# A change to a kernel

A Trainium2 kernel in raw Bass. Each change is traced through the code before it is run; then its result is given, and at the end why.

## The inputs

From the reference program:

~~~python
D_MODEL = 1024
BATCH = 1
SEQ = 1024
DEPTH = 2
GRID_W = 64
CTX_LEN = 256
N_EVEN = (DEPTH + 1) // 2
N_ODD = DEPTH // 2
EPS = 1e-6
ROPE_BASE = 10000.0
BLOCK = 128
F_GROUPS = 4
F_GROUP_DIM = 128
F_WIDTH = F_GROUPS * F_GROUP_DIM
MLA_HEADS = 8
MLA_NOPE = 64
MLA_ROPE = 32
MLA_V = 64
MLA_Q_RANK = 384
MLA_KV_RANK = 256
MLA_WIDTH = MLA_HEADS * MLA_V
MLA_SCALE = 1.0 / math.sqrt(MLA_NOPE + MLA_ROPE)
EVEN_SPLITS = (F_WIDTH, F_WIDTH, MLA_Q_RANK, MLA_KV_RANK, MLA_ROPE, MLA_WIDTH)
EVEN_IN = sum(EVEN_SPLITS)
KV_COL0 = 2 * F_WIDTH + MLA_Q_RANK
KV_COL1 = KV_COL0 + MLA_KV_RANK + MLA_ROPE
EVEN_OUT = F_WIDTH + MLA_WIDTH
GQA_HEADS = 16
GQA_KV_HEADS = 4
GQA_GROUP = GQA_HEADS // GQA_KV_HEADS
GQA_HEAD_DIM = 64
WINDOW = 128
GQA_Q = GQA_HEADS * GQA_HEAD_DIM
GQA_KV = GQA_KV_HEADS * GQA_HEAD_DIM
GQA_WIDTH = GQA_Q
GQA_SCALE = 1.0 / math.sqrt(GQA_HEAD_DIM)
ODD_SPLITS = (GQA_Q, GQA_KV, GQA_KV, GQA_WIDTH)
ODD_IN = sum(ODD_SPLITS)
N_EVEN_2 = (DEPTH + 1) // 2
def setup_inputs(seed=0):
    out = dict(first_inputs(seed))
    for name, value in second_inputs(seed + 1).items():
        if name != "x":
            out[name + "_2"] = value
    return out
def setup_inputs(seed=0):
    import zlib
    import numpy as np
    out = dict(_drawn_inputs(seed))
    spreads = {}
    factors = {'norm_g': 7.305,
     'e_q_norm': 8.0,
     'e_kv_norm': 8.0,
     'o_sink': 8.0,
     'lru_b_a_2': 64.0,
     'lru_b_x_2': 49.539}
    for name, (base, spread) in spreads.items():
        noise = np.random.default_rng([zlib.crc32(name.encode()), seed]).standard_normal(out[name].shape)
        drawn = base * np.exp(spread * noise) if base else spread * noise
        out[name] = __import__('jax').numpy.asarray(drawn.astype(out[name].dtype))
    for name, factor in factors.items():
        out[name] = (out[name] * factor).astype(out[name].dtype)
    return out
~~~

## The kernel

This version passes the check below. Parts that the changes do not touch are left out, as marked.

~~~python
from contextlib import ExitStack
import math
import numpy as np
import concourse.bass as bass
from concourse import mybir
F32 = mybir.dt.float32
F32R = mybir.dt.float32r
BF16 = mybir.dt.bfloat16
U32 = mybir.dt.uint32
ALU = mybir.AluOpType
ACT = mybir.ActivationFunctionType
AX_X = mybir.AxisListType.X
P = 128
D = 1024
KT = D // P
S = 1024
CTX = 256
NL, NCT = S // P, CTX // P
NT = NL + NCT
COLS = S + CTX
# ... lines 21 to 30 left out
SH, SD = 8, 64
S_SCALE = SD ** -0.5
HH = 4
LRU_AFTER = (2, 5, 8, 11)
LEVELS = 7
# ... lines 36 to 47 left out
NCB = 266
CS_WIN, CS_STRICT, NCS = 0, 256, 384
TAB = 1024
def shape_constants():
    f = np.float32
    i = np.arange(P)
    base, stage = np.zeros((P, NCB), f), np.zeros((P, NCS), f)
# ... lines 55 to 84 left out
    for m in range(LEVELS):
        size = P >> m
# ... lines 87 to 102 left out
        self.own, self.ins, self.sem = own, ins, None
    def then_inc(self, sem, n):
        self.ins.then_inc(sem, n)
        self.own.count[sem.name] = self.own.count.get(sem.name, 0) + n
        self.sem, self.at = sem, self.own.count[sem.name]
        return self
# ... lines 109 to 120 left out
def build(nc, A, out):
    with ExitStack() as ctx:
# ... lines 123 to 132 left out
        HT = sb("HT", [P, KT * COLS])
# ... lines 134 to 140 left out
        MOD = sb("MOD", [P, 2, 24, 2])
        ASC = sb("ASC", [P, 2, KT, 2])
# ... lines 143 to 150 left out
        def work(off, n):
            return WORK[:, off:off + n]
# ... lines 153 to 155 left out
        GB = [work(6144, 1024), work(7168, 1024)]
# ... lines 157 to 176 left out
        ev = {"act": sem("act_evicted"), "dve": sem("dve_evicted")}
        act_step = sem("act_step")
# ... lines 179 to 182 left out
        s_ready = sem("s_ready")
        p_ready = sem("p_ready")
        s_free = sem("s_free")
        dve_to_pe = sem("dve_to_pe")
# ... lines 187 to 199 left out
        decay_ready = sem("decay_ready")
        logs_ready = sem("logs_ready")
        units, by_index, n_by = {}, [], {"act": 0, "dve": 0}
        ring = {"size": BANKS, "next": 0}
        last_in_bank = [None] * BANKS
        def bank_is_free(pe, bank):
            if last_in_bank[bank] is not None:
                by, n = last_in_bank[bank]
                pe.wait_ge(ev[by], n)
# ... lines 209 to 212 left out
        def open_unit(pe, key, by):
            assert key not in units, key
            bank = ring["next"]
            ring["next"] = (bank + 1) % ring["size"]
            n_by[by] += 1
            bank_is_free(pe, bank)
            units[key] = (len(by_index), by, n_by[by], bank)
            by_index.append(key)
            last_in_bank[bank] = (by, n_by[by])
            return PS[:, bank * 512:(bank + 1) * 512]
# ... lines 223 to 226 left out
        def take(eng, key, by):
            assert units[key][1] == by, (key, by)
            return view(eng, key)
        def pe_read(eng, key):
            eng.wait_ge(unit_ready, units[key][0] + 1)
        def landed(eng, *keys):
            for key in keys:
                _, b, n, _ = units[key]
                eng.wait_ge(ev[b], n)
# ... lines 236 to 260 left out
        for name, c0 in (("g_gate0", 1536), ("g_gate1", 2048), ("g_kv", 1024), ("g_q0", 0), ("g_q1", 512)):
# ... lines 262 to 264 left out
        for name, c0 in (("r_gate", 1024), ("r_qk", 0), ("r_v", 512), ("s_gate", 3072), ("s_q", 1536),
                         ("s_k", 2048), ("s_v", 2560)):
# ... lines 267 to 269 left out
        for name, c0 in (("l_x", 2048), ("l_gate", 2560), ("h_gate", 1536), ("h_f", 512), ("h_q", 0), ("h_i", 1024)):
# ... lines 271 to 301 left out
        stick = Att("stick", [(t, h) for t in range(NL) for h in range(SH)],
                    len(mla.jobs) + len(gqa.jobs), 1024, 3, 3)
        def n_keys(att, t):
            if att is mla:
                return CTX if t < NCT else COLS
            if att is gqa:
                return CTX + P * (min(t + 2, NL) - max(t - 1, 0))
            return P * (t + 1)
        def score_at(att, j):
            o = att.bank0 * 512 + (j % att.bufs) * att.wide
            return PS[:, o:o + att.wide]
# ... lines 313 to 320 left out
        mla.P = [work(3840, 1280), work(5120, 1280)]
        mla.PT = [work(6400, 1280), work(15616, 1280)]
        mla.O = [work(16896, 512), work(17408, 512)]
        gqa.P = [work(11776, 640), work(12416, 640)]
        gqa.PT = [work(13056, 640), work(13696, 640)]
        gqa.O = [work(14336, 1024), work(15360, 1024)]
        stick.P = [HT[:, 2048:3072], HT[:, 3072:4096]]
        stick.PT = [HT[:, 4096:5120], HT[:, 5120:6144]]
        stick.O = [HT[:, 8192:8704], HT[:, 8704:9216]]
# ... lines 330 to 333 left out
        QN = work(12800, 768)
# ... lines 335 to 340 left out
        KT1 = HT[:, :].rearrange("p (h c) -> p h c", h=MH)
# ... lines 342 to 364 left out
        SQT = work(5888, 4096).rearrange("p (k c) -> p k c", k=4)
        SKT = work(9984, 4096).rearrange("p (k c) -> p k c", k=4)
        SV = work(14080, 4096).rearrange("p (t n) -> p t n", t=NL)
        SA = [HT[:, 0:1024], HT[:, 1024:2048]]
        SR, SSP = [HT[:, 6144:7168], HT[:, 9216:10240]], HT[:, 7168:8192]
        HQ = work(0, 4096).rearrange("p (t h c) -> p t h c", t=NL, h=HH)
        HB = work(4096, 4096).rearrange("p (t h c) -> p t h c", t=NL, h=HH)
        HV = work(8192, 4096).rearrange("p (t n) -> p t n", t=NL)
        LXW = S + CONV - 1
        LX = work(12288, LT * LXW).rearrange("p (k c) -> p k c", k=LT)
        XC = work(0, 4096).rearrange("p (k c) -> p k c", k=LT)
        LR = [work(8192, 1024), work(9216, 1024)]
        LTH, LM = work(10240, 1024), work(11264, 1024)
# ... lines 378 to 386 stand in the diff
        HON = HT[:, 9216:9728]
        HJ = HT[:, 9728:9856]
        NS = LEVELS + 2
        GW = TABL[:, :].rearrange("p (g c) -> p g c", g=8)
        def heads4(ap, n=4):
            return ap.rearrange("p (h c) -> p h c", h=n)
        block = ctx.enter_context(nc.Block())
        @block.tensor
        def _(pe):
            mm = nc.tensor.matmul
# ... lines 397 to 403 left out
            def project_t(key, w, f, c0, c1, by, k_rows=KT, src=None, m=P):
                bank = open_unit(pe, key, by)
# ... lines 406 to 410 left out
            def project_n(key, t, w, f0, f1, by, k_rows=KT, src=None):
                bank = open_unit(pe, key, by)
# ... lines 413 to 417 left out
            def transposes(key, ins_, by, m=P):
                bank = open_unit(pe, key, by)
# ... lines 420 to 427 left out
            bank = open_unit(pe, "vc", "dve")
# ... lines 429 to 500 left out
            def attention(att, q_ready, operands, values, prep):
                J = len(att.jobs)
                set_ring(pe, att.bank0)
                for j in range(att.steps):
                    if j < J:
                        t, h = att.jobs[j]
                        if h == 0:
                            q_ready(t)
                        if att is stick:
                            if j >= att.bufs:
                                pe.wait_ge(s_free, j - att.bufs + 1)
                        elif j >= att.bufs:
                            pe.wait_ge(p_ready, att.base + j - att.bufs + 1)
                        operands(j, t, h, score_at(att, j)).then_inc(s_ready, 1)
                        prep(t, h)
                    jj = j - att.lag - 2
                    if 0 <= jj < J:
                        t, h = att.jobs[jj]
                        n = n_keys(att, t) // P
                        for k in range((n + 3) // 4):
                            landed(pe, ("pt", att.name, jj, k))
                        bank = open_unit(pe, ("pv", att.name, jj), "dve")
                        for q in range(n):
                            last = mm(bank[:, 0:64], att.PT[jj % 2][:, q * P:(q + 1) * P], values(t, h, q),
                                      start=q == 0, stop=q == n - 1)
                        finish_unit(last)
                    jj = j - att.lag - 1
                    if 0 <= jj < J:
                        t, h = att.jobs[jj]
                        pe.wait_ge(p_ready, att.base + jj + 1)
                        n = n_keys(att, t) // P
                        for k, q in enumerate(range(0, n, 4)):
                            transposes(("pt", att.name, jj, k),
                                       [att.P[jj % 2][:, (q + r) * P:(q + r + 1) * P] for r in range(min(4, n - q))],
                                       "act" if k % 2 == 0 else "dve")
                    jj = j - att.lag - 3
                    if 0 <= jj < J and (jj == J - 1 or att.jobs[jj + 1][1] == 0):
                        t, _ = att.jobs[jj]
                        landed(pe, ("pv", att.name, jj))
                        o = att.O[t % 2]
                        for k in range(o.shape[1] // 512):
                            transposes(("ot", att.name, t, k), [o[:, (4 * k + r) * P:(4 * k + r + 1) * P] for r in range(4)], "dve")
                set_ring(pe, BANKS)
# ... lines 544 to 792 left out
            def stick_scores(j, t, h, sc):
# ... lines 794 to 798 left out
                mm(sc[:, c:c + P], q, SKT[r:r + 64, h // 2, c:c + P], start=True, stop=False)
                return mm(sc[:, c:c + P], ID_BF, STRICT_BF, start=False, stop=True)
            for name in ("s_q", "s_k"):
# ... lines 802 to 806 left out
            attention(stick, lambda t: None, stick_scores, lambda t, h, q: SV[:, q, h * SD:(h + 1) * SD],
                      lambda t, h: None)
            for t in range(NL):
                landed(pe, ("ot", "stick", t, 0))
            pe.sem_inc(layer_done, 1)
            boundary(3, "r_out")
            def lru_gates(ct):
                pe.wait_ge(gw_in, 16 * 16)
                pe.wait_ge(dve_to_pe, 4 + ct)
                for gate in range(2):
                    for half in range(2):
                        bank = open_unit(pe, ("lg", ct, gate, half), "act")
# ... lines 819 to 831 left out
            w = weights(pe, "h_i")
            for t in range(NL):
                project_n(("hv", t), t + NCT, w, 0, 512, "act" if t % 2 else "dve")
            pe.wait_ge(unit_ready, len(by_index))
            end_chunk("h_i")
            pe.sem_inc(layer_done, 1)
            def hg_level(t, m):
                if m == LEVELS:
                    if t == 0:
                        pe.wait_ge(dve_to_pe, 8)
# ... lines 842 to 850 stand in the diff
            def hg_out(t):
                pe.wait_ge(dve_to_pe, 8 + (t + 1) * (LEVELS + 1))
                transposes(("hkn", t), [HKD[:, h * P:(h + 1) * P] for h in range(HH)], "act")
                for m in range(LEVELS + 1):
                    landed(pe, ("hl", t, m))
                if t:
                    landed(pe, ("hkv", t - 1))
                bank = open_unit(pe, ("ho", t), "dve")
                for h in range(HH):
                    last = mm(bank[:, h * P:(h + 1) * P], HAT[t % 2][:, h * P:(h + 1) * P], HV[:, t, h * P:(h + 1) * P],
# ... lines 861 to 864 left out
            def hg_state(t):
                landed(pe, ("hkn", t))
                bank = open_unit(pe, ("hkv", t), "dve")
# ... lines 868 to 872 left out
            for t in range(NL + 1):
                after = {1: hg_out, 2: hg_state, 3: lambda t: (landed(pe, ("ho", t)), head_pairs_out("h", t, HON))}
                if t < NL:
                    hg_level(t, LEVELS)
                for m in range(LEVELS):
# ... lines 878 to 885 left out
        def _(act):
# ... lines 887 to 889 left out
            def link(ins):
                ins.then_inc(act_step, 1)
            def from_dve():
                got[0] += 1
                act.wait_ge(to_act, got[0])
            def give(ins):
                ins.then_inc(to_dve, 1)
# ... lines 897 to 923 left out
            def x_evict(b, i):
                c = slice(i * P, (i + 1) * P)
                bank = take(act, ("xt", b, i, 0), "act")
                for q in range(4):
                    if b < 2:
                        j = 0 if i >= NCT else 1
                        ins = f(HTv[:, q, c], bank[:, q * P:(q + 1) * P], ACT.Identity,
                                scale=ASC[:, b, q, j:j + 1], bias=MOD[:, b, q, j:j + 1])
# ... lines 932 to 934 left out
                ins.then_inc(ev["act"], 1)
            def y_rows(b, i):
                n = bound_at[b, i]
                for half in range(2):
                    bank = take(act, ("y", b, i, half), "act")
                    f(JUNK[:, 0:512], bank, ACT.Square, accum_out=SM[:, 4 + half:5 + half])
                    f(YB[n % 2][:, half * 512:(half + 1) * 512], bank, ACT.Copy).then_inc(ev["act"], 1)
                from_dve()
                give(f(SM[:, 7:8], SM[:, 6:7], ACT.Sqrt, scale=1.0 / D, bias=EPSC[:, :]))
            def boundary(b):
                tiles = [i for bb, i in bounds if bb == b]
                def high_parts(i):
                    c = slice(i * P, (i + 1) * P)
                    f(HTR[:, :, c], MIXT[:, :, c], ACT.Copy).then_inc(mix_high, 1)
                if b:
                    act.wait_ge(layer_done, closes[b])
                    high_parts(tiles[0])
                    for half in range(2):
                        w = weights(act, f"{out_chunks[b]}{half}")
                        for k in range(KT):
                            f(WHI[half][:, k, :], w[:, k, :], ACT.Copy).then_inc(w_high, 1)
# ... lines 956 to 970 left out
            def silu_gate(name, kt0, groups):
                for c0, c1 in groups:
                    for q in range(4):
                        bank = take(act, (name, q, c0), "act")
                        f(MIXT[:, kt0 + q, c0:c1], bank[:, 0:c1 - c0], ACT.Silu).then_inc(ev["act"], 1)
            def copy_unit(key, dst, n, rows=P):
                bank = take(act, key, "act")
                f(dst, bank[0:rows, 0:n] if len(dst.shape) == 2 else bank[0:rows, 0:n].rearrange("p (h c) -> p h c", h=dst.shape[1]),
                  ACT.Copy).then_inc(ev["act"], 1)
            def attention(att, logs, weigh, prep):
                J = len(att.jobs)
                for j in range(att.steps):
                    jj = j - att.lag
                    if 0 <= jj < J:
                        if jj >= 2:
                            pe_read(act, ("pt", att.name, jj - 2, (n_keys(att, att.jobs[jj - 2][0]) - 1) // 512))
                        weigh(jj)
                    if j < J:
                        prep(*att.jobs[j])
                    if logs and 0 <= j - 1 < J:
                        logs(j - 1)
                    jj = j - att.lag - 1
                    if 0 <= jj < J:
                        n = n_keys(att, att.jobs[jj][0])
                        for k, c in enumerate(range(0, n, 512)):
                            if k % 2 == 0:
                                m = min(512, n - c)
                                copy_unit(("pt", att.name, jj, k), att.PT[jj % 2][:, c:c + m], m)
# ... lines 999 to 1014 left out
            for n, (tag, ka) in enumerate([("l", k) for k in range(NL)] + [("c", k) for k in range(NCT)]):
# ... lines 1016 to 1018 left out
                for gp in range(2):
                    bank = take(act, ("fp", tag, ka, gp), "act")
                    f(FP[n % 2][:, 2 * gp:2 * gp + 2, :, :].rearrange("p g r c -> p (g r c)"), bank, ACT.Copy).then_inc(ev["act"], 1)
            for n in range(NT + 1):
# ... lines 1023 to 1027 left out
                if n:
# ... lines 1029 to 1031 left out
                    bank = take(act, ("kvt", t), "act")
                    f(KVAT[:, :, c], bank[:, 0:256].rearrange("p (k c) -> p k c", k=2), ACT.Copy)
                    f(KPT[64:96, c], bank[64:96, 256:384], ACT.Copy).then_inc(ev["act"], 1)
            for h in range(1, MH, 2):
                for c0, c1 in TG:
                    copy_unit(("kt", h, c0), KT1[0:64, h, c0:c1], c1 - c0, rows=64)
            for t in range(1, NT, 2):
                copy_unit(("vm", t), VM[:, t, :], 512)
            def mla_qt(t):
                for half in range(2):
                    copy_unit(("qt", t, half), QT1[t % 2][0:M_QK, 4 * half:4 * half + 4, :], 512, rows=M_QK)
            mla_qt(0)
            attention(mla, None, softmax(mla, M_SCALE), lambda t, h: mla_qt(t + 1) if t + 1 < NT and h == 4 else None)
# ... lines 1045 to 1048 left out
            for n in range(NT):
                copy_unit(("gkt", n), KT2[:, :, n * P:(n + 1) * P], 512)
            def gqa_qt(t):
                for half in range(2):
                    copy_unit(("gqt", t, half), QT2[t % 2][:, 4 * half:4 * half + 4, :], 512)
            gqa_qt(0)
            attention(gqa, None, softmax(gqa, G_SCALE), lambda t, h: gqa_qt(t + 1) if t + 1 < NL and h == 8 else None)
# ... lines 1056 to 1058 left out
            def head_rms(key, junk):
# ... lines 1060 to 1062 left out
                link(ins)
                give(f(SM[:, 36:40], SM[:, 32:36], ACT.Sqrt, scale=1.0 / P, bias=EPSC[:, :]))
            act.wait_ge(rt_zero, 1)
            for t in range(NL + 1):
                if t < NL:
                    copy_unit(("rv", t), VR[t % 2], 512)
                    bank = take(act, ("rt", t), "act")
                    f(RKT, bank[:, 256:512].rearrange("p (a c) -> p a c", a=2), ACT.Copy)
                    for r in range(2):
                        ins = f(RT[t % 2][64 * r:64 * r + 64, r::2, :],
                                bank[64 * r:64 * r + 64, 0:256].rearrange("p (a c) -> p a c", a=2), ACT.Copy)
                    ins.then_inc(ev["act"], 1)
# ... lines 1075 to 1092 stand in the diff
                act.wait_ge(s_free, j + 1)
                f(stick.P[j % 2][:, 0:n], SR[j % 2][:, 0:n], ACT.Exp).then_inc(p_ready, 1)
            nc.scalar.preload_act_table_set(EXP_AND_LN)
            attention(stick, stick_a, stick_b, lambda t, h: None)
            boundary(3)
            act.wait_ge(stream_out, 4)
            for c0, c1 in TGL:
                for q in (1, 3):
                    copy_unit(("l_x", q, c0), LX[:, q, c0 - CTX + 3:c1 - CTX + 3], 512)
            from_dve()
            nc.scalar.preload_act_table_set(EXP_AND_LN)
            f(SM[:, 44:48], SM[:, 40:44], ACT.Exp)
            f(SM[:, 44:48], SM[:, 44:48], ACT.Ln, bias=1.0)
            give(f(SM[:, 60:64], SM[:, 56:60], ACT.Exp))
            from_dve()
            give(f(SM[:, 72:76], SM[:, 68:72], ACT.Ln))
            def lru_gates(ct):
                if ct >= 2:
                    act.wait_ge(lru_done, ct - 1)
                for gate in range(2):
                    b0 = VB["b_a" if gate == 0 else "b_x"] + ct
                    for half in range(2):
                        bank = take(act, ("lg", ct, gate, half), "act")
                        dst = LR[ct % 2][:, half * 512:half * 512 + 512] if gate == 0 else LX[:, ct, half * 512:half * 512 + 512]
                        f(dst, bank, ACT.Sigmoid, bias=VC[:, b0:b0 + 1]).then_inc(ev["act"], 1)
                f(LTH, LR[ct % 2], ACT.Tanh, scale=SM[:, 52 + ct:53 + ct])
                give(f(LR[ct % 2], LR[ct % 2], ACT.Exp, scale=SM[:, 48 + ct:49 + ct]))
            for n, name in enumerate(("l_gate", "h_gate")):
                for g, (c0, c1) in enumerate(TGL):
                    for q in range(4):
                        u = 8 * n + 4 * g + q
                        bank = take(act, (name, q, c0), "act")
                        f(MIXT[:, 4 - 4 * n + q, c0:c1], bank[:, 0:c1 - c0], ACT.Silu).then_inc(ev["act"], 1)
                        if u in LRU_AFTER:
                            lru_gates(LRU_AFTER.index(u))
                        if u - 1 in LRU_AFTER:
                            from_dve()
                            give(f(LM, LM, ACT.Sqrt))
            def by_tiles(name, dst, q, g, c0):
                bank = take(act, (name, q, c0), "act")
                f(dst[:, 4 * g:4 * g + 4, q, :], bank.rearrange("p (t c) -> p t c", t=4), ACT.Copy).then_inc(ev["act"], 1)
# ... lines 1134 to 1138 left out
            for u in range(2 * NL):
                if u % 2:
                    if u < NL:
                        by_tiles("h_q", HQ, u % 4, u // 4, TGL[u // 4][0])
                    else:
                        copy_unit(("hv", u - NL), HV[:, u - NL, :], 512)
                h, r = divmod(u, 4)
                if r == 0:
                    from_dve()
                    f(HA, HA, ACT.Exp)
                    give(f(HL_, HA, ACT.Ln, bias=1.0))
                if r == 2:
                    from_dve()
                    give(f(HK[:, :, h, :], HTT, ACT.Exp, bias=SM[:, 72 + h:73 + h]))
            for t in range(NL + 1):
                for s in range(NS):
                    n = t * NS + s
# ... lines 1156 to 1161 stand in the diff
                        copy_unit(("hkn", t - 1), HKN, 512)
                        head_rms(("ho", t - 1), HJ)
            boundary(4)
        @block.vector
        def _(dve):
            class v:
                order = InOrder(dve, dve_step)
                memset = order.op(nc.vector.memset)
                tensor_copy = order.op(nc.vector.tensor_copy)
                tensor_tensor = order.op(nc.vector.tensor_tensor)
# ... lines 1172 to 1178 left out
            def link(ins):
                ins.then_inc(dve_step, 1)
# ... lines 1181 to 1183 left out
            def give(ins):
                ins.then_inc(to_act, 1)
            def tell_pe(ins):
                ins.then_inc(dve_to_pe, 1)
            dve.wait_ge(const_in, 48)
            link(v.memset(ONES[:, :], 1.0))
# ... lines 1190 to 1192 left out
            link(v.tensor_copy(STRICT_BF, STAGE[:, CS_STRICT:CS_STRICT + P]))
            bank = take(dve, "vc", "dve")
            v.tensor_copy(VC[:, 0:NVA], bank[:, 0:NVA])
            v.tensor_copy(VC[:, 128:128 + NVB], bank[:, 128:128 + NVB]).then_inc(ev["dve"], 1)
            dve.wait_ge(ev["dve"], 1)
            def modulation(l):
                for m in range(7):
                    if m < 6:
                        if m >= 2:
                            pe_read(dve, ("modt", l, m - 2))
                        bank = take(dve, ("mod", l, m), "dve")
                        v.tensor_copy(MROW[0:2, (m % 2) * 512:(m % 2) * 512 + 512], bank[0:2, :]).then_inc(ev["dve"], 1)
                    if m:
                        bank = take(dve, ("modt", l, m - 1), "dve")
                        b0 = VA["b_mod"] + 24 * l + 4 * (m - 1)
                        v.tensor_tensor(MOD[:, l, 4 * (m - 1):4 * m, :], bank[:, 0:8].rearrange("p (m j) -> p m j", j=2),
                                        VC[:, b0:b0 + 4].unsqueeze(2).to_broadcast([P, 4, 2]), ALU.add).then_inc(ev["dve"], 1)
# ... lines 1210 to 1213 left out
            def gate_rows(l, j):
                for n in range(2):
# ... lines 1216 to 1220 left out
                    v.tensor_copy(GB[j][:, n * 512:(n + 1) * 512], bank).then_inc(ev["dve"], 1)
# ... lines 1222 to 1231 left out
            def x_evict(b, i):
# ... lines 1233 to 1242 left out
                ins.then_inc(ev["dve"], 1)
            def boundary(b):
# ... lines 1245 to 1251 left out
                def low_parts(i):
                    c = slice(i * P, (i + 1) * P)
                    dve.wait_ge(mix_high, split_at[b, i] + 1)
                    v.tensor_tensor(MIXT_R[:, :, c], MIXT[:, :, c], HTR[:, :, c], ALU.subtract).then_inc(mix_low, 1)
                if b:
                    low_parts(tiles[0])
                    for half in range(2):
                        w = weights(dve, f"{out_chunks[b]}{half}")
                        for k in range(KT):
                            dve.wait_ge(w_high, 16 * (b - 1) + KT * half + k + 1)
                            v.tensor_tensor(low_slot(b, half)[:, k, :], w[:, k, :], WHI[half][:, k, :],
                                            ALU.subtract).then_inc(w_low, 1)
                    low_parts(tiles[1])
                for k, i in enumerate(tiles):
# ... lines 1266 to 1270 left out
                    if b in (1, 2):
                        g = GB[0 if i >= NCT else 1]
                        for half in range(2):
                            c = slice(half * 512, (half + 1) * 512)
                            bank = take(dve, ("y", b, i, half), "dve")
                            v.tensor_tensor(YB[n % 2][:, c], bank, g[:, c], ALU.mult).then_inc(ev["dve"], 1)
                        landed(dve, ("y", b, i, 1))
                        ins = v.tensor_tensor(x, x, YB[n % 2], ALU.add)
                        give(ins)
                        if b == 2:
                            from_act()
                            link(v.reciprocal(SM[:, 85:86], SM[:, 2 + n % 2:3 + n % 2]))
                            give(v.scalar_tensor_tensor(x, x, SM[:, 85:86], GB[1], ALU.mult, ALU.mult))
                    elif b > 2:
                        landed(dve, ("y", b, i, 1))
                        give(v.tensor_tensor(SM[:, 6:7], SM[:, 4:5], SM[:, 5:6], ALU.add))
                        from_act()
                        link(v.reciprocal(SM[:, 86:87], SM[:, 7:8]))
                        landed(dve, ("y", b, i, 1))
                        link(v.scalar_tensor_tensor(YB[n % 2], YB[n % 2], SM[:, 86:87], GB[b % 2], ALU.mult, ALU.mult))
                        ins = v.tensor_tensor(x, x, YB[n % 2], ALU.add)
                        if b < 4:
                            give(ins)
# ... lines 1294 to 1302 left out
            def copy_unit(key, dst, n, rows=P):
                bank = take(dve, key, "dve")
                v.tensor_copy(dst, bank[0:rows, 0:n]).then_inc(ev["dve"], 1)
            def rope(dst, src, c2, s2, tmp, heads, w):
                hf = w // 2
                cb = c2.unsqueeze(1).to_broadcast([P, heads, w])
                sb_ = s2.unsqueeze(1).to_broadcast([P, heads, w])
                v.tensor_tensor(dst, src, cb, ALU.mult)
                v.tensor_tensor(tmp[:, :, 0:hf], src[:, :, hf:w], sb_[:, :, 0:hf], ALU.mult)
                link(v.tensor_tensor(tmp[:, :, hf:w], src[:, :, 0:hf], sb_[:, :, hf:w], ALU.mult))
                return v.tensor_tensor(dst, dst, tmp, ALU.add)
            def attention(att, sums, stat, scale_pv, prep, mix0, col0):
                J = len(att.jobs)
                for j in range(att.steps):
# ... lines 1317 to 1323 stand in the diff
                        t, h = att.jobs[jj]
                        o = att.O[t % 2][:, h * 64:(h + 1) * 64]
                        if scale_pv:
                            c = 8 + 4 * (jj % 4)
                            dve.wait_ge(p_ready, att.base + jj + 1)
                            if att is gqa:
                                v.tensor_tensor(SM[:, c + 2:c + 3], SM[:, c + 2:c + 3], SM[:, c + 1:c + 2], ALU.add)
                            v.reciprocal(SM[:, c + 3:c + 4], SM[:, c + 2:c + 3])
                            bank = take(dve, ("pv", att.name, jj), "dve")
                            v.tensor_scalar(o, bank[:, 0:64], SM[:, c + 3:c + 4], None, ALU.mult).then_inc(ev["dve"], 1)
                        else:
                            bank = take(dve, ("pv", att.name, jj), "dve")
                            v.tensor_copy(o, bank[:, 0:64]).then_inc(ev["dve"], 1)
                    jj = j - att.lag - 1
                    if 0 <= jj < J:
                        n = n_keys(att, att.jobs[jj][0])
                        for k, c in enumerate(range(0, n, 512)):
                            if k % 2 == 1:
                                m = min(512, n - c)
                                copy_unit(("pt", att.name, jj, k), att.PT[jj % 2][:, c:c + m], m)
                    jj = j - att.lag - 3
                    if 0 <= jj < J and (jj == J - 1 or att.jobs[jj + 1][1] == 0):
                        t, _ = att.jobs[jj]
                        for k in range(att.O[0].shape[1] // 512):
                            into_mix(("ot", att.name, t, k), mix0 + 4 * k, col0 + t * P)
            def into_mix(key, kt0, c):
                bank = take(dve, key, "dve")
                m = MIXT[:, kt0:kt0 + 4, c:c + P]
                v.tensor_tensor(m, m, heads4(bank), ALU.mult).then_inc(ev["dve"], 1)
            def row_max(att, scale):
                def run(j):
                    t, h = att.jobs[j]
                    n = n_keys(att, t)
                    c = 8 + 4 * (j % 4)
                    dve.wait_ge(s_ready, att.base + j + 1)
                    link(v.tensor_reduce(SM[:, c + 3:c + 4], score_at(att, j)[:, 0:n], AX_X, ALU.max))
                    if att is gqa:
                        link(v.tensor_scalar(SM[:, c + 3:c + 4], SM[:, c + 3:c + 4], scale, SINK[:, h:h + 1], ALU.mult, ALU.max))
                        give(v.tensor_scalar(SM[:, c:c + 1], SM[:, c + 3:c + 4], -1.0, None, ALU.mult))
                    else:
                        give(v.tensor_scalar(SM[:, c:c + 1], SM[:, c + 3:c + 4], -scale, None, ALU.mult))
# ... lines 1365 to 1396 left out
            for tag, ka in [("l", k) for k in range(NL)] + [("c", k) for k in range(NCT)]:
# ... lines 1398 to 1402 left out
                tt(m, m, heads4(bank), ALU.mult).then_inc(ev["dve"], 1)
# ... lines 1404 to 1408 left out
            for t in range(NT):
# ... lines 1410 to 1414 left out
                v.tensor_scalar(QAN[t % 2], bank[:, 0:M_QR], SM[:, 88:89], None, ALU.mult).then_inc(ev["dve"], 1)
# ... lines 1416 to 1419 left out
                rope(KVN[t % 2][:, 320:352].unsqueeze(1), bank[:, 256:288].unsqueeze(1), C2[:, t], S2[:, t],
                     TMP1[:, 0:32].unsqueeze(1), 1, 32).then_inc(ev["dve"], 1)
# ... lines 1422 to 1437 left out
            def mla_q(t):
                for half in range(2):
                    bank = take(dve, ("qn", t, half), "dve")
                    src = heads4(bank[:, 0:384])
                    dst = heads4(QN[:, half * 384:(half + 1) * 384])
# ... lines 1443 to 1445 left out
                    rope(dst[:, :, M_NOPE:], src[:, :, M_NOPE:], C2[:, t], S2[:, t],
                         heads4(TMP1[:, 128 * half:128 * half + 128]), 4, M_ROPE).then_inc(ev["dve"], 1)
# ... lines 1448 to 1456 left out
            for t in range(NT):
# ... lines 1458 to 1467 left out
                v.tensor_copy(kn[:, :, 1, :], kn[:, :, 0, :]).then_inc(ev["dve"], 1)
            def gqa_q(t):
                for half in range(2):
                    bank = take(dve, ("gq", t, half), "dve")
                    if half == 0 and t:
                        pe_read(dve, ("gqt", t - 1, 1))
                    rope(heads4(QN2[:, half * 512:(half + 1) * 512], 8), heads4(bank, 8), C2[:, t], S2[:, t],
                         heads4(TMP2[:, half * 512:(half + 1) * 512], 8), 8, GD).then_inc(ev["dve"], 1)
            gqa_q(0)
            attention(gqa, None, row_max(gqa, G_SCALE), True,
                      lambda t, h: gqa_q(t + 1) if t + 1 < NL and h == 2 else None, 0, CTX)
# ... lines 1479 to 1486 left out
            def head_norm(key, dst):
                bank = take(dve, key, "dve")
                from_act()
                link(v.reciprocal(SM[:, 64:68], SM[:, 36:40]))
                return v.tensor_tensor(heads4(dst), heads4(bank), SM[:, 64:68].unsqueeze(2).to_broadcast([P, 4, P]), ALU.mult)
            for t in range(NL + 2):
                if t < NL:
                    bank = take(dve, ("rqk", t), "dve")
                    rn = RN[t % 2]
                    if t >= 2:
                        pe_read(dve, ("rk", t - 2))
                    link(rope(heads4(rn, 8), heads4(bank, 8), C2[:, t], S2[:, t], heads4(TMP3, 8), 8, RDK))
                    dec = BASE[:, CB_QD:CB_QD + 8].unsqueeze(2).to_broadcast([P, 8, RDK])
                    v.tensor_tensor(heads4(rn, 8), heads4(rn, 8), dec, ALU.mult).then_inc(ev["dve"], 1)
                if 1 <= t <= NL:
                    u = t - 1
                    bank = take(dve, ("rs", u), "dve")
                    v.tensor_tensor(heads4(RSC[u % 2]), heads4(bank),
                                    BASE[:, CB_CAUSAL:CB_CAUSAL + P].unsqueeze(1).to_broadcast([P, 4, P]), ALU.mult).then_inc(ev["dve"], 1)
                if 2 <= t:
                    into_mix(("rot", "r", t - 2), 0, CTX + (t - 2) * P)
                if 1 <= t <= NL:
                    u = t - 1
                    head_norm(("ro", u), ON).then_inc(ev["dve"], 1)
                    bank = take(dve, ("rk", u), "dve")
                    link(v.tensor_tensor(RST, RST, bank[:, 0:256].rearrange("p (a c) -> p a c", a=2), ALU.add))
# ... lines 1513 to 1539 stand in the diff
            lam = VC[:, VB["lam"]:VB["lam"] + 4]
            lbl = VC[:, VB["lb"]:VB["lb"] + 4]
            for ct in range(LT):
                v.memset(LX[:, ct, 0:CONV - 1], 0.0)
            for c0, c1 in TGL:
                for q in (0, 2):
                    copy_unit(("l_x", q, c0), LX[:, q, c0 - CTX + 3:c1 - CTX + 3], 512)
            v.scalar_tensor_tensor(SM[:, 40:44], lam, -1.0, lam, ALU.mult, ALU.min)
            give(v.tensor_tensor(SM[:, 56:60], lbl, lbl, ALU.subtract))
            from_act()
            v.scalar_tensor_tensor(SM[:, 40:44], lam, 0.0, SM[:, 44:48], ALU.min, ALU.subtract)
# ... lines 1551 to 1554 left out
            v.tensor_tensor(SM[:, 60:64], SM[:, 60:64], SM[:, 60:64], ALU.subtract)
            give(v.tensor_scalar(SM[:, 68:72], SM[:, 60:64], -1.0, 1.0, ALU.mult, ALU.add))
# ... lines 1557 to 1560 left out
            for ct in range(LT):
# ... lines 1562 to 1564 left out
                for q in range(1, CONV):
                    ins = v.scalar_tensor_tensor(XC[:, ct, :], LX[:, ct, q:q + S], cw[q], XC[:, ct, :], ALU.mult, ALU.add)
                tell_pe(ins)
            for ct in range(LT):
# ... lines 1569 to 1572 left out
                give(v.scalar_tensor_tensor(LM, LM, 1.0, LTH, ALU.add, ALU.mult))
# ... lines 1574 to 1578 left out
                m = MIXT[:, 4 + ct, CTX:]
# ... lines 1580 to 1582 left out
            def by_tiles(name, dst, q, g, c0):
                bank = take(dve, (name, q, c0), "dve")
                v.tensor_copy(dst[:, 4 * g:4 * g + 4, q, :], bank.rearrange("p (t c) -> p t c", t=4)).then_inc(ev["dve"], 1)
# ... lines 1586 to 1591 left out
            for u in range(2 * NL):
                if u % 2 == 0:
                    if u < NL:
                        by_tiles("h_q", HQ, u % 4, u // 4, TGL[u // 4][0])
                    else:
                        copy_unit(("hv", u - NL), HV[:, u - NL, :], 512)
                h, r = divmod(u, 4)
                x = HB[:, :, h, :]
                if r == 0:
                    give(v.scalar_tensor_tensor(HA, x, -1.0, x, ALU.mult, ALU.min))
                if r == 2:
                    from_act()
                    v.scalar_tensor_tensor(HA, x, 0.0, HL_, ALU.min, ALU.subtract)
                    give(v.tensor_tensor(HTT, HA, x, ALU.subtract))
# ... lines 1606 to 1611 left out
            for buf in HAT + HQK:
                v.memset(buf, 0.0)
            tell_pe(v.memset(HS, 0.0))
# ... lines 1615 to 1618 left out
            masks = TABL[:, :].bitcast(U32).rearrange("p (m c) -> p m c", m=LEVELS + 1)
            def mask_in(t, m):
                bank = take(dve, ("hl", t, m), "dve")
                v.copy_predicated(heads4(HAT[t % 2]), masks[:, m, :].unsqueeze(1).to_broadcast([P, HH, P]),
                                  heads4(bank)).then_inc(ev["dve"], 1)
            def decayed(t, s):
                d = HD[(t * NS + s) % HDN]
                dve.wait_ge(decay_ready, t * NS + s + 1)
                q, k = HQ[:, t, :, :], HK[:, t, :, :]
                if s < LEVELS:
# ... lines 1629 to 1642 stand in the diff
                else:
                    tell_pe(v.tensor_tensor(heads4(HKD), k, heads4(d), ALU.mult))
            def normed_out(t):
                head_norm(("ho", t), HON).then_inc(ev["dve"], 1)
            def new_state(t):
                bank = take(dve, ("hkv", t), "dve")
                for h in range(HH):
                    ins = v.scalar_tensor_tensor(HS[:, h, :], HS[:, h, :], SM[:, 76 + h:77 + h], bank[:, h * P:(h + 1) * P],
                                                 ALU.mult, ALU.add)
                ins.then_inc(ev["dve"], 1)
            for t in range(NL + 1):
                after = {1: normed_out, 2: new_state, 3: lambda t: into_mix(("rot", "h", t), 0, CTX + t * P)}
                if t < NL:
                    decayed(t, 0)
                    mask_in(t, LEVELS)
                    decayed(t, 1)
# ... lines 1659 to 1665 stand in the diff
            boundary(4)
        @block.gpsimd
        def _(pool):
            dma = pool.dma_start
            dma(BASE[:, :], A["t_base"]).then_inc(const_in, 16)
            dma(STAGE, A["t_stage"]).then_inc(const_in, 16)
            dma(SINK[:, :], A["o_sink"].broadcast_to([P, GH])).then_inc(const_in, 16)
            dma(TABL[:, :], A["t_tabs"][0]).then_inc(tab_in, 16)
            old = {0: None, 1: None, 2: X1, 3: X2, 4: X3}
            new = {1: X1, 2: X2, 3: X3, 4: out}
# ... lines 1676 to 1700 left out
            def log_decays():
# ... lines 1702 to 1705 left out
                for n in range(NL * NS):
                    t, s = divmod(n, NS)
                    d, b = HD[n % HDN], HB[:, t, :, :]
                    if n >= HDN:
                        pt, ps = divmod(n - HDN, NS)
                        pool.wait_ge(dve_to_pe, 8 + pt * (LEVELS + 1) + min(ps, LEVELS) + 1)
                    if s < LEVELS:
                        size = P >> s
                        hf = size // 2
                        bb = b.rearrange("p h (n c) -> p (h n) c", c=size)
                        dd = d.rearrange("p (n c) -> p n c", c=size)
# ... lines 1717 to 1724 left out
            for b in range(5):
# ... lines 1726 to 1730 left out
                if b >= 2:
                    dst, src = {2: (GB[1], A["final_g"].rearrange("(a n) -> a n", a=1)),
                                3: (GB[1], A["post_norm_w_2"][0:1, :]), 4: (GB[0], A["post_norm_w_2"][1:2, :])}[b]
                    dma(dst, src.broadcast_to([P, D])).then_inc(bcast_in, 16)
# ... lines 1735 to 1755 left out
        def _(sp):
            for n, (name, src) in enumerate(chunks):
                if n >= WS:
                    sp.wait_ge(w_used, n - WS + 1)
                sp.dma_start(slot_view(n), src).then_inc(w_in[n % WS], 16)
# ... lines 1761 to 1780 left out
~~~

## The check

Each version is built for the chip and then run in the instruction-level simulator with its race detector on. The run must end, and the outputs must be finite and agree with the reference within bounds. A version can fail by a data race, a semaphore race, a deadlock, NaN or inf, wrong values, a read of memory that it has not written, or a refusal by the build. The simulator fills memory that was never written with NaN and refuses most reads of bytes that still belong to an earlier tile. The race detector takes semaphore waits and drains, with what follows from them, as order. Queue order serves between TensorE's matmuls and transposes, except in the row-tile case below; on another engine it does not order a compute instruction's write after an earlier compute instruction's read, whatever the distance. It also counts as data races, when nothing orders them, two engines on one PSUM bank and 32-partition quadrant, reads included; two matmuls from different row tiles of one tiling mode into one bank and quadrant; and two Pool instructions in which different Q7 cores both read or both write the same 16 partitions, the cores being counted from each operand's start partition. A wait on an engine's compute instruction covers its earlier compute instructions. Most reads of SBUF or PSUM bytes last written under another tensor's name are refused, padding included.

## Change 1, to the kernel above

~~~diff
--- before.py
+++ after.py
@@ -378,9 +378,9 @@
         HK = work(12288, 4096).rearrange("p (t h c) -> p t h c", t=NL, h=HH)
         HA, HTT = MIXT[:, :, 0:P], MIXT[:, :, P:2 * P]
         HL_ = work(16400, 1024).rearrange("p (t c) -> p t c", t=NL)
-        HDN = 4
-        HD = [HT[:, 512 * n:512 * n + 512] for n in range(HDN)]
-        HQK = [HT[:, 2048 + 1024 * n:3072 + 1024 * n].rearrange("p (r c) -> p r c", r=2) for n in range(HDN)]
+        HD = [HT[:, 512 * n:512 * n + 512] for n in range(4)] + [work(16400 + 512 * n, 512) for n in range(3)]
+        HQK = [HT[:, 2048 + 1024 * n:3072 + 1024 * n].rearrange("p (r c) -> p r c", r=2) for n in range(4)]
+        HDN, HQN = len(HD), len(HQK)
         HAT = [HT[:, 6144:6656], HT[:, 6656:7168]]
         HQI, HKD, HKN = HT[:, 7168:7680], HT[:, 7680:8192], HT[:, 8192:8704]
         HS = HT[:, 8704:9216].rearrange("p (h c) -> p h c", h=HH)
@@ -842,9 +842,9 @@
                     k, q = HK[:, t], HQ[:, t]
                 else:
                     pe.wait_ge(dve_to_pe, 8 + t * (LEVELS + 1) + m + 1)
-                    buf = HQK[(t * LEVELS + m) % HDN]
+                    buf = HQK[(t * LEVELS + m) % HQN]
                     k, q = heads4(buf[:, 1, :]), heads4(buf[:, 0, :])
-                bank = open_unit(pe, ("hl", t, m), "dve")
+                bank = open_unit(pe, ("hl", t, m), "act" if m < 2 else "dve")
                 for h in range(HH):
                     last = mm(bank[:, h * P:(h + 1) * P], k[:, h, :], q[:, h, :], start=True, stop=True)
                 finish_unit(last)
@@ -1075,18 +1075,22 @@
                 if t:
                     head_rms(("ro", t - 1), TMP3B)
             silu_gate("s_gate", 4, TGL)
-            for name, dst in (("s_q", SQT), ("s_k", SKT)):
+            for name, dst, scale in (("s_q", SQT, S_SCALE), ("s_k", SKT, 1.0)):
                 for c0, c1 in TGL:
                     for q in (1, 3):
-                        copy_unit((name, q, c0), dst[:, q, c0 - CTX:c1 - CTX], 512)
+                        bank = take(act, (name, q, c0), "act")
+                        f(dst[:, q, c0 - CTX:c1 - CTX], bank, ACT.Copy, scale=scale).then_inc(ev["act"], 1)
             for t in range(1, NL, 2):
                 copy_unit(("sv", t), SV[:, t, :], 512)
             act.wait_ge(layer_done, 3)
             def stick_a(j):
                 n = n_keys(stick, stick.jobs[j][0])
                 a = SA[j % 2][:, 0:n]
-                from_dve()
-                link(f(a, a, ACT.Exp))
+                act.wait_ge(s_ready, stick.base + j + 1)
+                if j >= 2:
+                    act.wait_ge(s_free, j - 1)
+                f(a, score_at(stick, j)[:, 0:n], ACT.Abs)
+                f(a, a, ACT.Exp, scale=-1.0)
                 give(f(a, a, ACT.Ln, bias=1.0))
             def stick_b(j):
                 n = n_keys(stick, stick.jobs[j][0])
@@ -1156,6 +1160,18 @@
                     if t < NL:
                         act.wait_ge(diff_ready, n + 1)
                         f(HD[n % HDN], HD[n % HDN], ACT.Exp).then_inc(decay_ready, 1)
+                    if t < NL and s in (2, 4):
+                        m = s // 2 - 1
+                        size, hf = P >> m, P >> (m + 1)
+                        bank = take(act, ("hl", t, m), "act")
+                        if m == 0 and t >= 2:
+                            pe_read(act, ("ho", t - 2))
+                        if m == 0:
+                            act.wait_ge(ev["dve"], units["hl", t, LEVELS][2])
+                        for r in range(0, P, size):
+                            ins = f(heads4(HAT[t % 2])[r:r + hf, :, r + hf:r + size],
+                                    heads4(bank)[r:r + hf, :, r + hf:r + size], ACT.Copy)
+                        ins.then_inc(ev["act"], 1)
                     if t and s == 3:
                         if t >= 2:
                             pe_read(act, ("hkv", t - 2))
@@ -1317,7 +1333,8 @@
                     if sums and 0 <= j - 2 < J:
                         sums(j - 2)
                     if j < J:
-                        stat(j)
+                        if stat:
+                            stat(j)
                         prep(*att.jobs[j])
                     jj = j - att.lag - 2
                     if 0 <= jj < J:
@@ -1513,27 +1530,24 @@
                     for a in range(2):
                         ins = v.tensor_scalar(RST[:, a, :], RST[:, a, :], BASE[:, CB_GC + a:CB_GC + a + 1], None, ALU.mult)
                     ins.then_inc(ev["dve"], 1)
-            for name, dst in (("s_q", SQT), ("s_k", SKT)):
+            for name, dst, scale in (("s_q", SQT, S_SCALE), ("s_k", SKT, 1.0)):
                 for c0, c1 in TGL:
                     for q in (0, 2):
-                        copy_unit((name, q, c0), dst[:, q, c0 - CTX:c1 - CTX], 512)
+                        bank = take(dve, (name, q, c0), "dve")
+                        v.tensor_scalar(dst[:, q, c0 - CTX:c1 - CTX], bank, scale, None, ALU.mult).then_inc(ev["dve"], 1)
             for t in range(0, NL, 2):
                 copy_unit(("sv", t), SV[:, t, :], 512)
             dve.wait_ge(layer_done, 3)
-            def stick_a(j):
-                n = n_keys(stick, stick.jobs[j][0])
-                dve.wait_ge(s_ready, stick.base + j + 1)
-                give(v.tensor_scalar(SA[j % 2][:, 0:n], score_at(stick, j)[:, 0:n], S_SCALE, 40.0, ALU.mult, ALU.min))
             def stick_b(j):
                 n = n_keys(stick, stick.jobs[j][0])
                 z, sp, r = score_at(stick, j)[:, 0:n], SSP[:, 0:n], SR[j % 2][:, 0:n]
                 from_act()
-                link(v.scalar_tensor_tensor(sp, z, S_SCALE, SA[j % 2][:, 0:n], ALU.mult, ALU.max))
+                v.scalar_tensor_tensor(sp, z, 0.0, SA[j % 2][:, 0:n], ALU.max, ALU.add)
                 if j >= 2:
                     dve.wait_ge(p_ready, stick.base + j - 1)
                 link(v.tensor_tensor_scan(r[:, ::-1], sp[:, ::-1], sp[:, ::-1], 0.0, ALU.add, ALU.max))
-                v.scalar_tensor_tensor(r, z, S_SCALE, r, ALU.mult, ALU.subtract).then_inc(s_free, 1)
-            attention(stick, stick_b, stick_a, False, lambda t, h: None, 4, CTX)
+                v.tensor_tensor(r, z, r, ALU.subtract).then_inc(s_free, 1)
+            attention(stick, stick_b, None, False, lambda t, h: None, 4, CTX)
             dve.wait_ge(layer_done, 4)
             boundary(3)
             dve.wait_ge(stream_out, 4)
@@ -1629,14 +1643,14 @@
                     n = t * LEVELS + s
                     size = P >> s
                     hf = size // 2
-                    if n >= HDN:
-                        pe_read(dve, ("hl",) + divmod(n - HDN, LEVELS))
+                    if n >= HQN:
+                        pe_read(dve, ("hl",) + divmod(n - HQN, LEVELS))
                     cut = lambda ap: ap.rearrange("p (n c) -> p n c", c=size)
                     dd = cut(d)
                     qq = q.rearrange("p h (n c) -> p (h n) c", c=size)
                     kk = k.rearrange("p h (n c) -> p (h n) c", c=size)
-                    v.tensor_tensor(cut(HQK[n % HDN][:, 0, :])[:, :, hf:size], qq[:, :, hf:size], dd[:, :, hf:size], ALU.mult)
-                    tell_pe(v.tensor_tensor(cut(HQK[n % HDN][:, 1, :])[:, :, 0:hf], kk[:, :, 0:hf], dd[:, :, 0:hf], ALU.mult))
+                    v.tensor_tensor(cut(HQK[n % HQN][:, 0, :])[:, :, hf:size], qq[:, :, hf:size], dd[:, :, hf:size], ALU.mult)
+                    tell_pe(v.tensor_tensor(cut(HQK[n % HQN][:, 1, :])[:, :, 0:hf], kk[:, :, 0:hf], dd[:, :, 0:hf], ALU.mult))
                 elif s == LEVELS:
                     v.tensor_tensor(heads4(HQI), q, heads4(d), ALU.mult)
                     v.tensor_copy(SM[:, 76:80].unsqueeze(2), heads4(d)[:, :, P - 1:P])
@@ -1659,7 +1673,10 @@
                 for m in range(LEVELS):
                     if t < NL:
                         decayed(t, m + 2)
-                        mask_in(t, m)
+                        if m == 2:
+                            landed(dve, ("hl", t, 0), ("hl", t, 1))
+                        if m >= 2:
+                            mask_in(t, m)
                     if t and m in after:
                         after[m](t - 1)
             dve.wait_ge(layer_done, 6)
~~~

### Trace

1. The diff in order.
   - HD grows from 4 to 7 buffers, three of them at WORK columns 16400 to 17936. HDN becomes 7, and HQN = 4 indexes HQK.
   - PE indexes HQK by HQN, and `("hl", t, m)` opens for "act" when m < 2.
   - ACT scales the s_q copies. Its `stick_a` waits on s_ready and s_free, then runs Abs, Exp and Ln into SA.
   - ACT copies `hl(t,0)` at s = 2 and `hl(t,1)` at s = 4 into HAT.
   - DVE attention accepts `stat` None.
   - DVE scales its s_q copies, loses `stick_a`, and has a reworked `stick_b`.
   - DVE uses HQN in `decayed`.
   - DVE calls `mask_in` only for m >= 2, after a `landed` at m == 2.

2. HD space. Work buffer n = 6 ends at 16400 + 1536 = 17936. SV already ends at 14080 + 4096 = 18176, so it fits WORK. HK ends at 16384 and LX at 12288 + 4·1027 = 16396, so neither overlaps. HL_ (16400 to 17424) does overlap: ACT writes it and DVE reads it at r == 2, the last at u = 14. Pool's first write to HD[4] is n = 4, now without a dve_to_pe wait. Its start wait lies in the omitted lines 1702-1705. `logs_ready` exists, and the pool's diffs read HB, but the printed lines do not decide where it is raised. This stays unsettled.

3. HD reuse. At n = 7 pool waits for 8 + 0 + 0 + 1 = 9, the tell of decayed(0,0), which last read HD[0]. At n = 14, n - 7 = 7 gives ps = 7 and count 8 + 7 + 1 = 16, the HKD tell, which follows the HQI read. At n = 71, n - 7 = 64 = (7,1), count 8 + 56 + 2 = 66. Each covers the reader and, through decay_ready, ACT's Exp. No cycle results, since a wait always points at least six steps back.

4. HQK. Writer and reader use index t·7 + m modulo 4. DVE waits `pe_read` on the hl unit four back, by unit index, independent of the evicting engine. That closes.

5. Stick scores. SQT now carries S_SCALE from both engines, q = 1, 3 on ACT and q = 0, 2 on DVE. The new formula is max(z,0) + ln(1 + exp(-|z|)), which is softplus without overflow. The scan accumulates it, and z minus the scan goes to Exp. The STRICT mask is no longer multiplied by 0.125, which only makes masked entries more negative if they are large negatives. The values agree.

6. Stick order. Could ACT overwrite SA[j % 2] while DVE still reads it? At j = 2, `act.wait_ge(s_free, 1)` follows DVE's last instruction of job 0; at j = 63 it waits 62. Job j's scores are read by ACT after s_ready, and by DVE after `from_act()`, so the two readers of a bank are ordered. PE rewrites that buffer after s_free j + 1, behind both. Neighbouring jobs have two banks each of their own. Removing one `give` on DVE per job goes with one `from_dve` removed on ACT. ACT's Exp after Abs without link matches the handling of `f(SM[:, 44:48] ... Exp)` then Ln, where `f` must carry its own order. The three operands of DVE's ops hold one PSUM input each. Closed.

7. HAT copies on ACT. Level 0: size 128, hf 64, rows 0 to 63, columns 64 to 127. Level 1: size 64, hf 32, rows at 0 and 64, 32 each. Start partitions are 0 and 64, legal. Before m = 0, ACT waits for the DVE count of `hl(t, LEVELS)`, and for `ho(t-2)`, the last reader of HAT[t % 2]. DVE writes nothing to that HAT between `mask_in(t, LEVELS)` and m == 2.

8. Does `landed(dve, ("hl", t, 0), ("hl", t, 1))` truly wait for both copies? `landed` uses the number given in `open_unit` by `n_by[by] += 1`, so it covers the copy only if the copy is among ACT's evictions up to that number, as it is when ACT evicts in the order PE opens its "act" units. At t = 0 there is no hkn; the order is hl(0,0), hl(0,1) on both sides. That trip is sound.

9. At t = 1 ACT runs, by its printed lines: s = 2 copies `hl(1,0)`; s = 3 does `copy_unit(("hkn", t - 1), HKN, 512)`, giving hkn(0); s = 4 copies `hl(1,1)`. PE's side is `hg_out` at m = 1, whose `transposes(("hkn", t), ..., "act")` opens the unit. Whether `hg_level(t, 1)` precedes it stands in omitted lines 878-885. The printed DVE order settles this as far as it can: before the change DVE evicted hl(1,1) by `mask_in(t, m)` and only then `after[m](t - 1)`, i.e. ho(0). `hg_out` opens ho(0) for DVE, and numbering has to agree in the passing code, so PE opens hl(1,1) first, then hkn(0).

10. Counts. Let hl(1,0) be ACT number k. PE assigns hl(1,1) = k + 1 and hkn(0) = k + 2. ACT raises ev["act"] to k at hl(1,0), to k + 1 at hkn(0), and to k + 2 at hl(1,1). DVE's wait for hl(1,1) asks k + 1 and is met by the hkn(0) copy.

11. Does anything else hold DVE back? Before `mask_in(1,2)` DVE ran decayed(1,4), which waits decay_ready 9 + 4 + 1 = 14. ACT raises that with the s = 4 Exp, ahead of the hl(1,1) copy in the same trip. `take` of hl(1,2) waits for PE only. So `copy_predicated` into HAT[1], whose operand spans all 128 × 512, has no order against ACT's write of the level-1 blocks. The predicate selects other elements, yet the access covers the same bytes, and the two are on different engines.

12. Other effects of the swap. The reuse of hl(1,1)'s bank asks k + 1 as well, so that guard no longer proves ACT has read the bank. The `hkn` wait in `hg_state` asks k + 2, later than needed, and is harmless: no deadlock follows. The same inversion recurs for t = 2 to 7.

13. Weighing. The stick rewrite and the HD and HQK indices close on printed waits; HL_ against HD[4] is undecided. The misnumbered eviction leaves ACT's and DVE's writes to HAT unordered in every trip from t = 1, whatever the timing. The forecast is a data race on HAT, with the PSUM bank of hl(t,1) exposed by the same wait.

Verdict before the run: it fails with a data race (chance of passing: 8 in 100).

### Result

The version failed with a data race.

~~~text
RaceCondition: Single-core race (core 0)
WRITE(HT) without proper synchronization with prior op WRITE(HT) which is Activation instruction #1689, but this WRITE is only synchronized with Activation instructions through #1688.
Prior Instruction I-17530 : ACT Activation wait:S[decay_ready]>=14 out=[dt.float32@HT_set+6688:[[10240, 32], [128, 4], [1, 32]]] in=[dt.float32@PS_set+1056:[[4096, 32], [128, 4], [1, 32]], 0, 1, 0] func=ActivationFunctionType.Copy  update:S[act_step]++1
Current Instruction I-25119 : DVE CopyPredicated wait:S[dve_to_pe]>=21 out=[dt.float32@HT_set+6656:[[10240, 128], [1, 512]]] in=[dt.uint32@TABL_set+256:[[1024, 128], [0, 4], [1, 128]], dt.float32@PS_set+2560:[[4096, 128], [1, 512]]]  update:S[dve_evicted]++1
~~~

## Trying a fix

Steps 9 to 11 found it: Activation #1689 is hl(1,1)'s copy into HAT[1] (6688 = 6656 + 32); I-25119 is mask_in(1,2), ordered only through #1688. The repair tried copies hl(t,1) before hkn(t-1), matching PE's numbering; banks 2 and 5 fit that order.

~~~diff
--- before.py
+++ after.py
@@ -1161,6 +1161,6 @@
                         act.wait_ge(diff_ready, n + 1)
                         f(HD[n % HDN], HD[n % HDN], ACT.Exp).then_inc(decay_ready, 1)
-                    if t < NL and s in (2, 4):
-                        m = s // 2 - 1
+                    if t < NL and s in (2, 3):
+                        m = s - 2
                         size, hf = P >> m, P >> (m + 1)
                         bank = take(act, ("hl", t, m), "act")
~~~

ACT now evicts hl(t,0), hl(t,1), hkn(t-1), the order in which PE numbers them, so `landed` and the bank guard mean the right copies. The earlier wait at s = 3 needs only decayed(t,1), whose Exp was issued at s = 1, so no cycle arises. What remains is a hidden fault: HD[4] against HL_ rests on omitted lines, and the final values were not reached. The balance favours a pass. Chance of passing: 88 in 100.

The patched version passed the check.

The run confirms the cure: the race is gone, no second fault was reported, and the values agree; the patched version was not run on a chip. ACT's hkn(t-1) copy and `head_rms` now wait behind hl(t,1). Moving the `s == 3` block behind the s = 4 copy could give the same order, untested. The forecast's "needs only decayed(t,1)" is false: PE also needs the bank free, and its queue puts hl(t,LEVELS) and hl(t,0) first.

## Why change 1 failed

A unit's number n counts PE's openings for its engine, and the semaphore counts that engine's evictions. So `landed` by itself covers a given copy only where the copy is among the engine's first n evictions; evicting in the order in which PE opens that engine's units ensures this. The copy of hkn(0), evicted ahead of its number, stayed covered; that of hl(1,1), evicted behind its number, did not. The rule comes from `open_unit` and `landed`. Before the change DVE evicted every hl unit, and all writes to HAT sat in DVE's ordered queue. Harm on a chip is unclear: the mask table is left out, but the right values after the patch suggest that mask 2 spares the elements that the copy writes.

The trace in hindsight. Steps 9 to 11 decided it. Step 9 inferred the order of left-out PE lines from DVE's earlier evictions; the banks in the message and the passing run support it. Step 6 is false in "hold one PSUM input each": `tensor_tensor_scan` reads only `sp`, in SBUF, so it has none. Step 2's doubt about HL_ and HD[4] stands unchanged in the patched version, so the check finds no fault there; the deciding lines are still left out. Step 12 is right that the bank's own guard asks only k+1, but step 13 is false in calling the PSUM bank of hl(t,1) exposed: `hg_state` runs `landed(pe, ("hkn", t))`, a wait for k+2 that only the hl(1,1) copy meets, before PE opens hkv(0), and bank 2 comes round only after that.

To carry over. When an eviction moves to another engine whose units are awaited by count, compare that engine's eviction order with the producer's opening order, from the first trip in which another unit of that engine comes between.
